# A change to a kernel

A Trainium2 kernel in raw Bass for eight cores. Each change is traced through the code before it is run; then its result is given, and at the end why.

## The inputs

From the reference program:

~~~python
D_MODEL = 1024
BATCH = 1
SEQ = 1024
DEPTH = 1
CHUNK = 64
LEFT_CHUNKS = 8
BAND = (LEFT_CHUNKS + 1) * CHUNK
REL_CLIP = 128
REL_TABLE = CHUNK + REL_CLIP
RWKV_HEAD_DIM = 64
RWKV_WIDTH = D_MODEL
RWKV_HEADS = RWKV_WIDTH // RWKV_HEAD_DIM
DECAY_LORA = 64
ICLR_LORA = 64
GATE_LORA = 160
RWKV_IN = 3 * RWKV_WIDTH + DECAY_LORA + ICLR_LORA + GATE_LORA
ATT_HEAD_DIM = 64
ATT_WIDTH = D_MODEL
ATT_HEADS = ATT_WIDTH // ATT_HEAD_DIM
IN_WIDTH = RWKV_IN + 3 * ATT_WIDTH + 2 * D_MODEL
MEM_TOKENS = 256
MEM_HEADS = 4
MEM_WIDTH = D_MODEL // 2
MEM_HEAD_DIM = MEM_WIDTH // MEM_HEADS
FFN_HIDDEN = ((8 * D_MODEL) // 3 + 255) // 256 * 256
NORM_EPS = 1e-6
GROUP_NORM_EPS = 64e-5
MASK_VALUE = -1e30
kernel_name = "hybrid_rwkv7_chunkattn_gated_block"
_drawn_inputs = setup_inputs
def setup_inputs(seed: int = 0) -> dict:
    key = jax.random.key(seed)
    ks = iter(jax.random.split(key, 48))
    def nrm(shape, scale):
        return jax.random.normal(next(ks), shape, jnp.float32) * scale
    def gain(width=D_MODEL):
        return 1.0 + nrm((DEPTH, width), 0.02)
    L = DEPTH
    return {
        "x": nrm((BATCH, SEQ, D_MODEL), 1.0),
        "mem": nrm((BATCH, MEM_TOKENS, D_MODEL), 1.0),
        "g_pre_mix": gain(),
        "g_post_mix": gain(),
        "w_in": nrm((L, D_MODEL, IN_WIDTH), D_MODEL ** -0.5),
        "shift_mix": jax.random.uniform(next(ks), (L, RWKV_IN), jnp.float32),
        "decay_base": jax.random.uniform(next(ks), (L, RWKV_WIDTH), jnp.float32, -6.0, -1.0),
        "decay_up": nrm((L, DECAY_LORA, RWKV_WIDTH), DECAY_LORA ** -0.5),
        "iclr_base": nrm((L, RWKV_WIDTH), 0.5),
        "iclr_up": nrm((L, ICLR_LORA, RWKV_WIDTH), ICLR_LORA ** -0.5),
        "gate_up": nrm((L, GATE_LORA, RWKV_WIDTH), GATE_LORA ** -0.5),
        "key_norm_scale": 0.85 + nrm((L, RWKV_WIDTH), 0.02),
        "key_iclr_scale": 1.0 + nrm((L, RWKV_WIDTH), 0.02),
        "bonus_scale": nrm((L, RWKV_HEADS, RWKV_HEAD_DIM), 0.1),
        "lnx_w": gain(RWKV_WIDTH),
        "lnx_b": nrm((L, RWKV_WIDTH), 0.02),
        "rel_bias": nrm((L, ATT_HEADS, REL_TABLE), 0.1),
        "w_branch_a": nrm((L, RWKV_WIDTH, D_MODEL), RWKV_WIDTH ** -0.5),
        "w_branch_b": nrm((L, ATT_WIDTH, D_MODEL), ATT_WIDTH ** -0.5),
        "w_out": nrm((L, D_MODEL, D_MODEL), D_MODEL ** -0.5),
        "g_pre_cross": gain(),
        "g_post_cross": gain(),
        "g_mem": gain(),
        "w_q_mem": nrm((L, D_MODEL, MEM_WIDTH), D_MODEL ** -0.5),
        "w_kv_mem": nrm((L, D_MODEL, 2 * MEM_WIDTH), D_MODEL ** -0.5),
        "w_o_mem": nrm((L, MEM_WIDTH, D_MODEL), MEM_WIDTH ** -0.5),
        "g_pre_ffn": gain(),
        "g_post_ffn": gain(),
        "w_ffn_in": nrm((L, D_MODEL, 2 * FFN_HIDDEN), D_MODEL ** -0.5),
        "w_ffn_out": nrm((L, FFN_HIDDEN, D_MODEL), FFN_HIDDEN ** -0.5),
    }
def setup_inputs(seed=0):
    import zlib
    import numpy as np
    out = dict(_drawn_inputs(seed))
    spreads = {}
    factors = {'g_post_mix': 3.771,
     'key_norm_scale': 3.572,
     'key_iclr_scale': 3.351,
     'lnx_w': 3.913,
     'lnx_b': 3.724,
     'rel_bias': 5.006,
     'g_pre_cross': 4.537,
     'g_post_cross': 12.656,
     'g_mem': 2.949,
     'g_pre_ffn': 3.923,
     'g_post_ffn': 26.455}
    for name, (base, spread) in spreads.items():
        noise = np.random.default_rng([zlib.crc32(name.encode()), seed]).standard_normal(out[name].shape)
        drawn = base * np.exp(spread * noise) if base else spread * noise
        out[name] = __import__('jax').numpy.asarray(drawn.astype(out[name].dtype))
    for name, factor in factors.items():
        out[name] = (out[name] * factor).astype(out[name].dtype)
    return out
~~~

## The kernel

This version passes the check below. Parts that the changes do not touch are left out, as marked.

~~~python
from contextlib import ExitStack
import numpy as np
import concourse.bass as bass
from concourse import mybir
F32 = mybir.dt.float32
F32R = mybir.dt.float32r
ALU = mybir.AluOpType
ACT = mybir.ActivationFunctionType
AX = mybir.AxisListType
P = 128
CORES = 8
D = 1024
# ... lines 13 to 16 left out
PAIRS = D // P
# ... lines 18 to 25 left out
BAND = BANDT * P
# ... lines 27 to 48 left out
C_BLK = C_RST + HALF
C_N = C_BLK + PER
(MIX_R, MIX_K, MIX_V, DEC_B, ICL_B, KNS, KIS, BON) = range(8)
PP = 8
Q_PRE = PAIRS * PP
Q_LORA = Q_PRE + KT
Q_MEM = Q_LORA + 3
Q_N = Q_MEM + KT
PAIR_BLOCKS = ("k", "v", "ak", "av", "r", "aq")
WHOLE_BLOCKS = ("r", "aq")
LORA_BLOCKS = 3
BLOCK_ORDER = [(name, i) for i in range(PAIRS) for name in PAIR_BLOCKS]
BLOCK_ORDER[1:1] = [("l0", 0)]
BLOCK_ORDER += [(f"{name}{h}", PAIRS) for name in ("mk", "mv") for h in range(MH)]
BLOCK_ORDER += [("l1", PAIRS), ("l2", PAIRS)]
BLOCKS = len(BLOCK_ORDER)
SPLIT_BLOCKS = [(name, i) for name, i in BLOCK_ORDER if name not in WHOLE_BLOCKS]
SPLIT_NAMES = {name for name, _ in SPLIT_BLOCKS}
RAWS, SPLITS = 2, 2
SQRT_SET, SIGMOID_SET, EXP_SET, SILU_SET = "sqrt_and_others", "sigmoid_and_others", "natural_log_exp_and_others", "silu_and_others"
# ... lines 69 to 87 stand in the diff
PLACES = {f"seq{n}": ["0"] for n in range(1, 15)}
PLACES.update({name: [ONE] for name in ("out", "bon", "r", "aq", "l1", "l2", "mk1", "mk3", "mv1", "mv3", "mV0", "mV1")})
PLACES.update({name: [X_] for name in ("k", "pT0", "pT1", "own", "kk", "TB", "TK", "D32", "ownF", "KE", "H", "mT0", "ga", "wb")})
PLACES.update({name: [T_] for name in ("A", "B", "v", "TQ", "X32", "F", "ownQ", "mT1", "gb")})
PLACES.update({name: [U_] for name in ("avT", "TV", "up0", "up1", "ak", "Y", "ownK", "QE", "mk0", "mk2", "mv0", "mv2")})
PLACES.update({name: ["0", ONE] for name in ("av", "l0")})
PLACES["sc"] = [U_, "0", ONE]
LATE_SPLITS = [SPLIT_BLOCKS.index((name, PAIRS)) for name in ("mk0", "mk1")]
INVERSE_OPS = 2 * B32 + 1
ITERATIONS = PAIRS + 2
def product_of(name):
    product = name.rstrip("0123456789")
    if product in PARTS:
        return product, name == f"{product}0", name == f"{product}{PARTS[product] - 1}"
    if name == "yv":
        return "Y", True, False
    return name, name != "Y", True
def steps_at(i, slot):
    scan, after = 1 <= i <= PAIRS, i >= 2
    found = PE_SCAN.get(slot, []) + PE_ATT.get(slot, []) if scan else []
    if i < PAIRS:
        found = found + (PE_UP if i else PE_UP_FIRST).get(slot, [])
    if i == PAIRS:
# ... lines 111 to 125 stand in the diff
        for slot in range(SLOTS):
            for name in steps_at(i, slot):
                product, _, last = product_of(name)
                if last:
                    for place in PLACES[product]:
                        at[place] = at.get(place, 0) + 1
                        counts[place, product, i] = at[place]
    return counts
class Env:
    def __init__(self, nc, ctx):
        self.nc, self.ctx = nc, ctx
    def sb(self, name, shape, dt=F32, ctx=None):
        return (ctx or self.ctx).enter_context(self.nc.sbuf_tensor(name, shape, dt))
    def sem(self, *names):
        found = [self.ctx.enter_context(self.nc.semaphore(n)) for n in names]
        return found if len(found) > 1 else found[0]
def hybrid_block(nc, a, out):
    with ExitStack() as ctx:
        e = Env(nc, ctx)
        e.d, e.out = a, out
# ... lines 146 to 174 left out
def norm_phase(e):
    nc, d = e.nc, e.d
    with ExitStack() as ctx:
        xb = e.sb("x_tok", [P, NT, D], ctx=ctx)
        junk = e.sb("squares", [P, D], ctx=ctx)
# ... lines 180 to 236 left out
            for g in range(2):
                for kt in range(KT):
                    vec.wait_ge(hi_made, g * KT + kt + 1)
                    nc.vector.scalar_tensor_tensor(out=e.lo[:, kt, cols(g)], in0=bank(kt), scalar=e.par[:, Q_PRE + kt:Q_PRE + kt + 1],
                                                   in1=e.hi[:, kt, cols(g)].bitcast(F32), op0=ALU.mult, op1=ALU.subtract).then_inc(lo_made, 1)
        @block.gpsimd
        def _(pool):
            for b in range(SPLITS):
                pool.wait_ge(e.w_high, b + 1)
                nc.gpsimd.tensor_tensor(e.w_lo[:, b], e.w_raw[:, b], e.w_hi[:, b].bitcast(F32), ALU.subtract).then_inc(e.w_low, 1)
        @block.tensor
        def _(pe):
            pe.wait_ge(e.const_in, 16)
            for g in range(2):
                pe.wait_ge(x_normed, 4 * g + 4)
                for kt in range(KT):
                    if g:
                        pe.wait_ge(lo_made, kt + 1)
                    for t in range(4):
# ... lines 256 to 269 stand in the diff
POOL_NEXT = {11: ["b"], 12: ["bt"], 13: ["kq"], 14: ["kp", "kt"], 15: ["rt"], 16: ["bias"]}
SKEW_AT = 3
def cleared_at(slot):
    done = sum(n for at, n in LEVELS_AT.items() if at < slot)
    return range(done, done + LEVELS_AT.get(slot, 0))
def mix_phase(e, mix):
    nc, d = e.nc, e.d
    sb = lambda name, shape, dt=F32: e.sb(name, shape, dt, mix)
    counts = count_products()
    raw, whi, wlo = e.w_raw, e.w_hi, e.w_lo
    lora, a = e.mem_k, e.mem_v
    lup = sb("lora_up", [P, P])
    om = sb("one_minus", [P, Q_N])
    kz, vz, L = (sb(n, [P, SEQ]) for n in ("k_cm", "v_cm", "decay"))
    dec, kk = e.sg[:, 0], e.sg[:, 1]
    kq, bt, kt_ = (sb(n, [P, SEQ]) for n in ("kq", "bt", "kt"))
    rz, rk = (e.sgate[:, n] for n in range(2))
    lam_own = sb("decay_own", [P, P])
    rt = sb("rt_own", [P, 2, P])
    lam = sb("chunk_decay", [P, 3, NC])
# ... lines 290 to 299 left out
    GT, H = (sb(n, [P, 2, NT, N]) for n in ("chunk_map", "chunk_add"))
    st = sb("state", [P, 2, N])
    kT, vT, mask = (sb(n, [P, BAND]) for n in ("att_k", "att_v", "att_mask"))
    pr, bias = (sb(n, [P, 2, BAND]) for n in ("probs", "bias"))
# ... lines 304 to 338 left out
    om_made, scaled, tanh_made, sg_made = e.sem("om_made", "scaled", "tanh_made", "sg_made")
    scanned, exps, sq_made, ln_made, root_made, am_made, products, dec_set = e.sem("scanned", "exps", "sq_made", "ln_made", "root_made", "am_made", "products", "dec_set")
    a_copied, start_in, inv, t_set, yv_mm = e.sem("a_copied", "inv_start_in", "inverse", "t_set", "yv_mm")
# ... lines 342 to 346 left out
    SCALED = [(name, i) for name, i in BLOCK_ORDER if name in ("l0", "l1", "l2", "k", "v", "r")]
# ... lines 348 to 363 left out
    def gate_unit(u):
        if u % GATE_RING < RAWS:
            return halves(raw[:, u % GATE_RING].rearrange("p k n -> p (k n)"))
        if u % GATE_RING == RAWS:
            return halves(kk)
        return halves(dec if u < GATE_RING else flat(bias[:]))
    def gate_unit_used(eng, u):
        name, n = ("ga", u) if u < PARTS["ga"] else ("gb", u - PARTS["ga"])
        if n == PARTS[name] - 1:
            product_done(eng, name, PAIRS)
        else:
            eng.wait_ge(g_used, u + 1 - (name == "gb"))
    b_homes = [vz[:], L[:], bt[:], kq[:], kt_[:], flat(bias[:]), flat(A_lane[:]), kz[:]]
# ... lines 377 to 382 left out
    def _(sp):
# ... lines 384 to 394 left out
        def load_b_unit(n):
            if n == 0:
                product_done(sp, "TK", PAIRS)
            elif n == B_UNITS - 2:
                sp.wait_ge(inv, INVERSE_OPS * PAIRS)
            elif n == B_UNITS - 1:
                product_done(sp, "mV1", PAIRS)
            sp.dma_start(halves(b_homes[n]), halves(d["mix_units"][GATE_UNITS + n])).then_inc(b_in[n], 16)
        for b in range(RAWS, BLOCKS):
            if BLOCK_ORDER[b] == ("mk0", PAIRS):
# ... lines 405 to 418 left out
        for n in range(B_UNITS):
            load_b_unit(n)
    @block.gpsimd
    def _(pool):
        tt = nc.gpsimd.tensor_tensor
        def split(n):
            if n < len(SPLIT_BLOCKS):
                pool.wait_ge(w_hi, n + 1)
                product_done(pool, *SPLIT_BLOCKS[n - SPLITS])
                tt(wlo[:, n % SPLITS], loaded(pool, *SPLIT_BLOCKS[n]), whi[:, n % SPLITS].bitcast(F32), ALU.subtract).then_inc(w_lo, 1)
        def split_after(name, i):
            n = split_of(name, i) + SPLITS
            if n not in LATE_SPLITS:
                split(n)
        def next_pair(name, i):
            if name == "bias":
                pool.wait_ge(bias_in, 16 * (i + 1))
                pool.wait_ge(mask_in, 16)
                tt(bias[:], bias[:], many(mask[:], 2), ALU.add).then_inc(bias_masked, 1)
            elif name == "b":
# ... lines 439 to 444 stand in the diff
            elif name == "bt":
                pool.wait_ge(products, made("b", i))
                pool.wait_ge(exps, 4 * i + 4)
                tt(bt[:], bt[:], L[:], ALU.mult).then_inc(products, 1)
            elif name == "kq":
                if i:
                    filled_with(pool, "TQ", i)
                tt(kq[:], kk, dec, ALU.mult).then_inc(products, 1)
            elif name == "kp":
                pool.wait_ge(am_made, i + 1)
                tt(kz[:], kz[:], a[:], ALU.mult).then_inc(products, 1)
            elif name == "kt":
                pool.wait_ge(products, made("kp", i))
                if i:
                    filled_with(pool, "TK", i)
                tt(kt_[:], kz[:], L[:], ALU.mult).then_inc(products, 1)
            elif name == "rt":
                taken_out(pool, "r", i)
                tt(rt[:, i % 2], rz, lam_own[:], ALU.mult).then_inc(products, 1)
        tt(e.h_own[:], e.hi[:, :, OWN - 1:].bitcast(F32), e.lo[:, :, OWN - 1:].bitcast(F32), ALU.add).then_inc(own_made, 1)
        for i in range(ITERATIONS):
            for slot in range(SLOTS):
                if i < PAIRS:
                    for name in POOL_NEXT.get(slot, ()):
                        next_pair(name, i)
                if (i, slot) == (PAIRS, 8):
                    for n in LATE_SPLITS:
# ... lines 472 to 479 stand in the diff
        def project(name, i, kts, spans):
            n = split_of(name, i)
            s = n % SPLITS
            places, banks = PLACES[name], banks_of(name)
            if kts[0] == 0:
                pe.wait_ge(w_lo, n + 1)
            for kt in kts:
                for b, cols in enumerate(spans):
                    to = banks[b][:, 0:cols.stop - cols.start]
                    mm(to, whi[:, s, kt], e.hi[:, kt, cols], start=kt == 0, stop=False)
                    mm(to, whi[:, s, kt], e.lo[:, kt, cols], start=False, stop=False)
                    last = mm(to, wlo[:, s, kt], e.hi[:, kt, cols], start=False, stop=kt == KT - 1)
                    if kt == KT - 1 and (len(places) > 1 or b == len(spans) - 1):
                        last.then_inc(filled[places[b] if len(places) > 1 else places[0]], 1)
        of_rows = [(c, j, h) for first in (0, 1) for c in range(NT) for j, h in ((0, first), (1, 1 - first))]
        of_quarters = [(c, j, h) for c in range(NT) for j in range(2) for h in range(2)]
        all_but_last = lambda order: [(c, j, h) for c, j, h in order if (c, h) != (NT - 1, 1)]
        crossed = ((0, 0), (1, 1), (0, 1), (1, 0))
        def step(name, i):
            product, first, _ = product_of(name)
            if first:
                for place in PLACES[product]:
                    if counts[place, product, i] > 1:
                        pe.wait_ge(emptied[place], counts[place, product, i] - 1)
            part = int(name[len(name.rstrip("0123456789")):] or 0)
            one = lambda n: mm(*n, start=True, stop=True, skip_group_check=True)
            banks = banks_of(product)
            done = filled[PLACES[product][0]]
            if product in ("ga", "gb"):
                u = part + (PARTS["ga"] if product == "gb" else 0)
# ... lines 510 to 514 left out
                last.then_inc(done if part == PARTS[product] - 1 else g_used, 1)
            elif product == "wb":
# ... lines 517 to 520 left out
                if part == PARTS[product] - 1:
                    last.then_inc(done, 1)
            elif product in PARTS:
                n = KT // PARTS[product]
                spans = {"k": hs, "v": hs}
                recent = [slice(SEQ - BAND, SEQ - BAND // 2), slice(SEQ - BAND // 2, SEQ)]
                project(product, i, range(n * part, n * part + n), spans.get(product, recent))
            elif name in ("r", "aq"):
# ... lines 529 to 536 left out
            elif name in ("l1", "l2"):
                project(name, i, range(KT), [slice(SEQ - RECENT, SEQ)])
            elif name in ("mT0", "mT1"):
# ... lines 540 to 544 left out
            elif name[:2] in ("mk", "mv"):
                taken_out(pe, "mT0", i)
                taken_out(pe, "mT1", i)
                project(name, i, range(KT), [mem_cols])
            elif name in ("mV0", "mV1"):
                taken_out(pe, "mv2", i)
                taken_out(pe, "mv3", i)
# ... lines 552 to 554 left out
            elif name in ("up0", "up1"):
# ... lines 556 to 560 left out
            elif name == "kk":
                pe.wait_ge(sq_made, i + 1)
                for h in range(2):
                    last = mm(banks[h], ones, kk[:, hs[h]], start=True, stop=True)
# ... lines 565 to 568 left out
            elif name == "avT":
                taken_out(pe, "av", i - 1)
# ... lines 571 to 573 left out
            elif name == "sc":
                taken_out(pe, "ak", i - 1)
                taken_out(pe, "aq", i - 1)
# ... lines 577 to 594 left out
            elif name in ("TV", "TB", "TQ", "TK"):
                src = {"TB": bt, "TK": kt_, "TQ": kq, "TV": vz}[name]
                if name == "TV":
# ... lines 598 to 603 left out
            elif name[:3] == "seq":
# ... lines 605 to 607 left out
                for j in range(2):
                    state = H[rows[j], 0, 0, :] if c == 1 else st[rows[j], c % 2, :]
                    last = one((banks[0][rows[j], 0:N], GT[rows[j], c % 2, c // 2, :], state))
                last.then_inc(done, 1)
            elif name == "yv":
# ... lines 613 to 618 left out
            elif name == "Y":
                pe.wait_ge(yv_mm, i - 1)
                taken_out(pe, "ownQ", i - 1)
                taken_out(pe, f"seq{NC - 2}", i)
# ... lines 623 to 625 left out
            elif name == "A":
# ... lines 627 to 644 left out
            elif name == "X32":
                taken_out(pe, "A", i)
                pe.wait_ge(t_set, 2 * i)
# ... lines 648 to 651 left out
            elif name == "D32":
# ... lines 653 to 658 left out
            elif name == "F":
                taken_out(pe, "D32", i)
                taken_out(pe, "TB", i)
# ... lines 662 to 664 left out
            elif name == "ownF":
# ... lines 666 to 669 left out
            elif name == "KE":
                taken_out(pe, "F", i)
# ... lines 672 to 676 left out
            elif name == "ownK":
                taken_out(pe, "ownF", i)
# ... lines 679 to 682 left out
            elif name == "ownQ":
                taken_out(pe, "ownF", i)
                taken_out(pe, "TQ", i)
# ... lines 686 to 689 left out
            elif name == "QE":
                taken_out(pe, "F", i)
                taken_out(pe, "TQ", i)
# ... lines 693 to 695 left out
            elif name == "H":
                taken_out(pe, "KE", i)
                taken_out(pe, "TV", i)
# ... lines 699 to 703 left out
        for i in range(ITERATIONS):
            for slot in range(SLOTS):
                for name in steps_at(i, slot):
                    step(name, i)
    @block.scalar
    def _(act):
        go = nc.scalar.activation
        def load_bias(i):
            act.wait_ge(e.bias_out, 16 * (i + 1))
            act.dma_start(bias[:], e.bias_d[2 * i:2 * i + 2].rearrange("h p c -> p h c")).then_inc(bias_in, 16)
        def split(n):
# ... lines 715 to 717 left out
        def split_after(name, i):
            n = split_of(name, i) + SPLITS
            if n not in LATE_SPLITS:
                split(n)
# ... lines 722 to 727 left out
        def last_pair(name, i):
            part = int(name[-1]) if name[-1].isdigit() else 0
            if name in ("exp0", "exp1"):
                act.wait_ge(top_made, i)
                go(pr[:, part], pr[:, part], ACT.Exp, bias=less_top[:, part:part + 1], accum_out=sums[:, part:part + 1]).then_inc(probs_made, 1)
# ... lines 733 to 747 left out
        def scan(name, i):
            place = PLACES[name][0]
            filled_with(act, name, i)
            if name == "A":
                for q in range(BLK):
                    part = slice(q * B32, (q + 1) * B32)
                    at_ = q % PER * B32
                    go(A32[part], by_chunk(two_of(name)[part])[:, :, at_:at_ + B32], ACT.Copy).then_inc(a_copied, 1)
            elif name in ("TV", "TB", "TQ", "TK"):
                dst = {"TB": Bm, "TK": Km, "TQ": Qm, "TV": Vm}[name]
                if name == "TV":
                    go(tile(e.v_own, i - 1), tile(two_of(name), NT - 1), ACT.Copy).then_inc(v_kept, 1)
                go(wide(dst), two_of(name), ACT.Copy).then_inc(emptied[place], 1)
            elif name == "D32":
                for odd in odd_rows:
                    done = go(T[odd, :, 0:B32], by_chunk(two_of(name)[odd])[:, :, 0:B32], ACT.Copy)
                done.then_inc(emptied[place], 1)
            elif name == "F":
                go(wide(FA), two_of(name), ACT.Copy).then_inc(emptied[place], 1)
            elif name == "ownF":
                go(FO[:], by_bank(two_of(name))[:, :, 0:C], ACT.Copy).then_inc(emptied[place], 1)
            elif name == "Y":
                go(by_bank(tile(e.y_tok, i - 2)), by_bank(two_of(name))[:, :, 0:N], ACT.Copy).then_inc(emptied[place], 1)
        def next_pair(name, i):
            if name == "bias":
# ... lines 773 to 777 left out
            elif name == "l0":
# ... lines 779 to 781 left out
                done.then_inc(scaled, 1)
                split_after(name, i)
                taken_out(act, name, i)
                go(lora[0:N, :], lora[0:N, :], ACT.Tanh).then_inc(tanh_made, 1)
            elif name in ("up0", "up1"):
# ... lines 787 to 792 left out
                go(L[:, hs[part]], banks_of(name)[0], ACT.Sigmoid, bias=param(i, DEC_B))
                go(a[:, hs[part]], banks_of(name)[1], ACT.Sigmoid, bias=param(i, ICL_B)).then_inc(emptied[U_], 1)
                if part and i + 1 < PAIRS:
                    load_lora_up(i + 1)
            elif name in ("k", "v"):
                filled_with(act, name, i)
                act.wait_ge(om_made, 1)
                if i:
                    if name == "k":
                        act.wait_ge(products, made("rk", i - 1))
                    else:
                        filled_with(act, "TV", i)
                for h in range(2):
                    done = go((kz if name == "k" else vz)[:, hs[h]], banks_of(name)[h], ACT.Copy, scale=less(i, MIX_K if name == "k" else MIX_V))
                done.then_inc(scaled, 1)
                split_after(name, i)
            elif name == "r":
                filled_with(act, name, i)
                go(rz, one_of(name)[:, 1:P + 1], ACT.Copy, scale=less(i, MIX_R)).then_inc(scaled, 1)
            elif name in ("ak", "av"):
                filled_with(act, name, i)
                for h in range(2):
                    done = go((kT if name == "ak" else vT)[:, h * BAND // 2:(h + 1) * BAND // 2], banks_of(name)[h][:, 0:BAND // 2], ACT.Copy)
                    if name == "av":
# ... lines 817 to 823 stand in the diff
            elif name == "exps":
                act.wait_ge(scanned, 2 * i + 2)
                if i == 0:
                    act.wait_ge(dec_set, 1)
                nc.scalar.preload_act_table_set(EXP_SET)
                L3, dec3 = by_chunk(L[:]), by_chunk(dec)
                go(lam[:, i % 3, :], L3[:, :, C - 1], ACT.Exp, scale=-EXP_HALF).then_inc(exps, 1)
                go(dec3[:, :, 1:], L3[:, :, 0:C - 1], ACT.Exp, scale=-EXP_HALF).then_inc(exps, 1)
                go(lam_own[:], L[:, OWN:], ACT.Exp, scale=-EXP_HALF).then_inc(exps, 1)
                act.wait_ge(exps, 4 * i + 3)
                go(L[:], L[:], ACT.Exp, scale=EXP_HALF).then_inc(exps, 1)
            elif name == "sq":
                taken_out(act, "k", i)
                go(kk, kz[:], ACT.Square, scale=param(i, KNS)).then_inc(sq_made, 1)
            elif name == "root":
                taken_out(act, "kk", i)
                go(kk, kk, ACT.Ln).then_inc(ln_made, 1)
                act.wait_ge(ln_made, i + 1)
                go(kk, kk, ACT.Exp, scale=-0.5).then_inc(root_made, 1)
            elif name == "am":
                act.wait_ge(products, made("b", i))
                go(a[:], a[:], ACT.Identity, scale=param(i, KIS), bias=less(i, KIS)).then_inc(am_made, 1)
        def memory(name, i):
            part = int(name[-1]) if name[-1].isdigit() else 0
            if name == "load":
# ... lines 849 to 851 left out
            elif name == "squares":
# ... lines 853 to 857 left out
            elif name == "root_of_mean":
# ... lines 859 to 861 left out
            elif name == "splits":
                for n in LATE_SPLITS:
                    split(n)
            elif name == "scaled":
# ... lines 866 to 868 left out
            elif name in ("mT0", "mT1"):
# ... lines 870 to 874 left out
            elif name in ("ga", "gb"):
                if name == "ga":
                    nc.scalar.preload_act_table_set(SIGMOID_SET)
                    act.wait_ge(products, made("rt", PAIRS - 1))
                filled_with(act, name, i)
                go(e.sg[:, ("ga", "gb").index(name)], two_of(name), ACT.Sigmoid).then_inc(emptied[PLACES[name][0]], 1)
            elif name in ("l1", "l2"):
                filled_with(act, name, i)
                go(e.sgate[:, part - 1], one_of(name)[:, P:2 * P], ACT.Copy, scale=om[:, Q_LORA + part:Q_LORA + part + 1]).then_inc(scaled, 1)
                taken_out(act, name, i)
                go(e.sgate[:, part - 1], e.sgate[:, part - 1], ACT.Sigmoid).then_inc(sg_made, 1)
            else:
                filled_with(act, name, i)
                n = HALF if name[:2] == "mV" else MEM
                dst = {"mk": e.mem_k, "mv": kz, "mV": e.mem_v}[name[:2]]
                go(dst[:, part * n:(part + 1) * n], one_of(name)[:, 0:n], ACT.Copy).then_inc(emptied[PLACES[name][0]], 1)
                if name[:2] != "mV":
                    split_after(name, i)
        nc.scalar.preload_act_table_set(SIGMOID_SET)
        load_lora_up(0)
# ... lines 895 to 905 stand in the diff
                    for name in ACT_ATT.get(slot, ()):
                        last_pair(name, i)
# ... lines 908 to 913 stand in the diff
    @block.vector
    def _(vec):
        tt, ts, stt = nc.vector.tensor_tensor, nc.vector.tensor_scalar, nc.vector.scalar_tensor_tensor
        def shift(dst, mix_, name, i):
            src = two_of(name)
            vec.wait_ge(scaled, scaled_to(name, i))
            upper = stt(out=dst[:, HALF:], in0=src[:, HALF - 1:SEQ - 1], scalar=mix_, in1=dst[:, HALF:], op0=ALU.mult, op1=ALU.add)
            if name == "l0":
                upper.then_inc(emptied[ONE], 1)
            stt(out=dst[:, 1:HALF], in0=src[:, 0:HALF - 1], scalar=mix_, in1=dst[:, 1:HALF], op0=ALU.mult, op1=ALU.add).then_inc(emptied[PLACES[name][0]], 1)
        def shift_own(dst, mix_, name, i):
            vec.wait_ge(scaled, scaled_to(name, i))
            first = 0 if name == "r" else P - 1
            stt(out=dst, in0=one_of(name)[:, first:first + P], scalar=mix_, in1=dst, op0=ALU.mult, op1=ALU.add).then_inc(emptied[ONE], 1)
        def state(name, i):
            c = int(name[3:])
            filled_with(vec, name, i)
            stt(out=st[:, (c + 1) % 2, :], in0=one_of(name)[:, 0:N], scalar=lam[:, (i - 2) % 3, c:c + 1], in1=H[:, c % 2, c // 2, :],
                op0=ALU.mult, op1=ALU.add).then_inc(emptied["0"], 1)
        def last_pair(name, i):
            if name == "sc":
                vec.wait_ge(bias_masked, i)
                filled_with(vec, name, i)
                for j, place in ((0, U_), (1, "0")):
                    b = BANKS_OF[place][0]
                    nc.vector.tensor_tensor_reduce(out=pr[:, j], in0=e.psum[:, b * HALF:b * HALF + BAND], in1=bias[:, j], scale=1.0, scalar=-3e38, op0=ALU.add, op1=ALU.max,
# ... lines 940 to 948 left out
        def next_pair(name, i):
            if name == "shift k":
                shift(kz, param(i, MIX_K), "k", i)
            elif name == "shift v":
                shift(vz, param(i, MIX_V), "v", i)
            elif name == "l0":
                shift(lora, e.par[:, Q_LORA:Q_LORA + 1], name, i)
            elif name == "r":
                shift_own(rz, param(i, MIX_R), name, i)
            elif name in ("scan0", "scan1"):
                n = int(name[4])
                taken_out(vec, f"up{n}", i)
                nc.vector.tensor_tensor_scan(L[:, hs[n]], e.consts[:, C_RST:C_RST + HALF], L[:, hs[n]], 0.0, ALU.mult, ALU.add).then_inc(scanned, 1)
            elif name == "kk":
                filled_with(vec, name, i)
                for h in range(2):
                    done = ts(kk[:, hs[h]], banks_of(name)[h], 1e-24, None, ALU.max)
                done.then_inc(emptied[X_], 1)
            elif name == "kk normed":
                vec.wait_ge(root_made, i + 1)
                stt(out=kk, in0=kz[:], scalar=param(i, KNS), in1=kk, op0=ALU.mult, op1=ALU.mult).then_inc(products, 1)
        def memory(name, i):
# ... lines 971 to 977 left out
            elif name in ("mT0", "mT1"):
# ... lines 979 to 984 left out
            elif name in ("l1", "l2"):
                shift_own(e.sgate[:, part - 1], e.par[:, Q_LORA + part:Q_LORA + part + 1], name, i)
        def levels(i, slot):
            n = INVERSE_OPS * (i - 1)
            if slot == 2:
                vec.wait_ge(start_in, 16 * i)
            for s in cleared_at(slot):
# ... lines 992 to 998 left out
        def scan(name, i):
# ... lines 1000 to 1002 left out
                stt(out=rk, in0=rz, scalar=param(i - 1, BON), in1=kz[:, OWN:], op0=ALU.mult, op1=ALU.mult).then_inc(products, 1)
            elif name == "A":
                vec.wait_ge(a_copied, BLK * i)
                nc.vector.tensor_copy(AT[:], by_chunk(two_of(name))[:, :, B32:C]).then_inc(emptied[T_], 1)
                by_lane = A32[:].rearrange("p n (j x) -> p j x n", x=1).broadcast_to([P, B32, 2, NB])
                nc.vector.transpose(A_lane[:].rearrange("p j i -> p i j"), by_lane).then_inc(inv, 1)
            elif name == "B":
                filled_with(vec, name, i)
                tt(Bs[:], by_chunk(two_of(name)), many(const(C_LOW, C), NB), ALU.mult).then_inc(emptied[T_], 1)
            elif name == "own":
                filled_with(vec, name, i)
                upto = const(C_UPEQ, C).rearrange("p (j a t) -> p j a t", j=1, a=1).broadcast_to([P, 2, 2, C])
                src = two_of(name).rearrange("p (j a t) -> p j a t", j=2, t=C)[:, :, 0:2]
                tt(own[:], src, upto, ALU.mult).then_inc(emptied[X_], 1)
            elif name == "blocks":
                if i > 1:
                    vec.wait_ge(t_set, 2 * (i - 1))
                vec.wait_ge(inv, n + INVERSE_OPS - 2)
                nc.vector.transpose(T32[:].rearrange("p (c m) -> p c m", m=B32), T_lane[:].rearrange("p i c -> p c i")).then_inc(inv, 1)
                vec.wait_ge(inv, n + INVERSE_OPS - 1)
# ... lines 1023 to 1028 stand in the diff
                ts(X32[:], by_chunk(two_of(name))[:, :, 0:B32], -1.0, None, ALU.mult).then_inc(emptied[T_], 1)
            elif name == "KE":
                filled_with(vec, name, i)
                taken_out(vec, "TK", i)
                tt(by_head(Km), by_head(Km), two_of(name).rearrange("p (j c k) -> p j c k", j=2, k=N), ALU.subtract).then_inc(emptied[X_], 1)
            elif name == "ownK":
                filled_with(vec, name, i)
                tt(Kr[:], own[:, :, 1], by_bank(two_of(name))[:, :, 0:C], ALU.subtract).then_inc(emptied[U_], 1)
            elif name == "ownQ":
                filled_with(vec, name, i)
                tt(Gr[:], by_bank(rt[:, (i - 1) % 2]), by_bank(two_of(name))[:, :, 0:C], ALU.subtract).then_inc(emptied[T_], 1)
            elif name == "QE":
                filled_with(vec, name, i)
                tt(GT[:].rearrange("p h c k -> p (h c) k"), many(const(C_EYE, N), NB), by_chunk(two_of(name)), ALU.subtract).then_inc(emptied[U_], 1)
            elif name == "H":
                filled_with(vec, name, i)
                scale = lam[:, (i - 1) % 3].rearrange("p (c h k) -> p h c k", h=2, k=1).broadcast_to([P, 2, NT, N])
                tt(H[:], two_of(name).rearrange("p (h c k) -> p h c k", h=2, k=N), scale, ALU.mult).then_inc(emptied[X_], 1)
        ts(om[:], e.par[:], -1.0, 1.0, ALU.mult, ALU.add).then_inc(om_made, 1)
        nc.vector.memset(by_chunk(dec)[:, :, 0], 1.0).then_inc(dec_set, 1)
        vec.wait_ge(om_made, 1)
        for i in range(ITERATIONS):
            for slot in range(SLOTS):
                states = [name for name in steps_at(i, slot) if name[:3] == "seq"]
# ... lines 1053 to 1068 stand in the diff
                if 1 <= i <= PAIRS:
                    for name in VEC_ATT.get(slot, ()):
                        last_pair(name, i)
                for name in of_next:
                    next_pair(name, i)
                if i == PAIRS:
                    for name in VEC_MEMORY.get(slot, ()):
# ... lines 1076 to 1081 stand in the diff
LAST = {name: FIRST[name] + k for name, k in UNITS}
N_UNITS = sum(k for _, k in UNITS)
FFN_UNITS = (FIRST["f0g"], FIRST["fd"])
RING, SPLIT_RING = 9, 4
WHOLE = ("co",)
SPLIT_UNITS = [u for name, k in UNITS if name not in WHOLE for u in range(FIRST[name], FIRST[name] + k)]
WHOLE_UNITS = [u for name, k in UNITS if name in WHOLE for u in range(FIRST[name], FIRST[name] + k)]
def splits_after():
    after = {}
    for k, u in enumerate(SPLIT_UNITS):
        if k >= SPLIT_RING:
            used = max([SPLIT_UNITS[k - SPLIT_RING]] + [w for w in WHOLE_UNITS if w <= u - RING])
            after.setdefault(used, []).append(k)
    return after
SPLITS_AFTER = splits_after()
(ROW_LNW, ROW_LNB, ROW_POST_MIX, ROW_PRE_CROSS, ROW_POST_CROSS, ROW_PRE_FFN, ROW_POST_FFN) = range(7)
GAIN_ROWS, ROW_PLACES = 7, 5
NORM_ROWS = [n % ROW_PLACES for n in (ROW_POST_MIX, ROW_PRE_CROSS, ROW_POST_CROSS, ROW_PRE_FFN, ROW_POST_FFN)]
GN_STEPS = ["sum", "mean", "center", "square", "var", "ms", "rs", "scale", "gain", "add"]
def tail_phase(e):
    nc, d = e.nc, e.d
    with ExitStack() as ctx:
# ... lines 1104 to 1248 left out
        def _(act):
# ... lines 1250 to 1253 left out
            def split(k):
# ... lines 1255 to 1259 left out
            def used(name):
                for u in range(FIRST[name], LAST[name]):
                    for k in SPLITS_AFTER.get(u, ()):
                        split(k)
# ... lines 1264 to 1268 left out
            def root(n):
# ... lines 1270 to 1280 left out
            for k in range(SPLIT_RING):
                split(k)
# ... lines 1283 to 1293 left out
            root(0)
            act.wait_ge(x_made, 1)
            squares_of(1, x[:])
            root(1)
# ... lines 1298 to 1305 left out
            for h in range(MH):
                go(pr[:, h], span(6, D)[:, h * MEM:(h + 1) * MEM], ACT.Exp, bias=sm[:, 1, h:h + 1], accum_out=sm[:, 2, h:h + 1]).then_inc(s_exp, 1)
# ... lines 1308 to 1315 left out
            root(2)
            act.wait_ge(x_made, 2)
            squares_of(3, x[:])
            root(3)
# ... lines 1320 to 1337 left out
            root(4)
        @block.vector
        def _(vec):
            tt, ts, stt = nc.vector.tensor_tensor, nc.vector.tensor_scalar, nc.vector.scalar_tensor_tensor
            def split(k):
# ... lines 1343 to 1346 left out
            def used(name, n=None):
                for u in range(FIRST[name], LAST[name]) if n is None else [FIRST[name] + n]:
                    for k in SPLITS_AFTER.get(u, ()):
                        split(k)
# ... lines 1351 to 1366 left out
            def normed(n):
# ... lines 1368 to 1400 left out
            for k in range(SPLIT_RING):
                split(k)
# ... lines 1403 to 1420 left out
            normed(1)
# ... lines 1422 to 1435 left out
            normed(3)
# ... lines 1437 to 1487 left out
def lay_out(i):
# ... lines 1489 to 1493 left out
    aq, ak, av = (blocks_of(cols(base + n * D, D)) for n in range(3))
    lora = np.zeros((D, LORA_BLOCKS * P), win.dtype)
    lora[:, 0:288] = cols(3 * D, 288)
    by_name = {"k": k, "r": r, "v": v, "ak": ak, "av": av, "aq": aq}
# ... lines 1498 to 1536 left out
~~~

## The check

Each version is built for the chip and then run in the instruction-level simulator with its race detector on. The run must end, and the outputs must be finite and agree with the reference within bounds. A version can fail by a data race, a semaphore race, a deadlock, NaN or inf, wrong values, a read of memory that it has not written, or a refusal by the build. The simulator fills memory that was never written with NaN and refuses most reads of bytes that still belong to an earlier tile.

## Change 1, to the kernel above

~~~diff
--- before.py
+++ after.py
@@ -69,19 +69,21 @@
 SLOTS = 18
 PE_SCAN = {0: ["A"], 2: ["B"], 4: ["TV"], 7: ["own"], 9: ["TB"], 10: ["TQ"], 11: ["TK"], 12: ["X32"], 13: ["D32"], 14: ["F", "ownF"], 15: ["KE", "ownK", "ownQ"], 16: ["QE", "H"]}
 PE_ATT = {1: ["sc"], 3: ["avT"], 5: ["pT0"], 6: ["pT1"], 7: ["out"], 8: ["bon"]}
-PE_STATE = {2 + n: [f"seq{n + 1}"] for n in range(10)}
-PE_STATE.update({12: ["seq11", "seq12"], 13: ["yv", "seq13", "seq14"]})
+PE_STATE = {2: ["seq1"], 12: ["yv", "Y"]}
+PE_STATE.update({3 + n: [f"seq{2 * n + 2}", f"seq{2 * n + 3}"] for n in range(4)})
+PE_STATE.update({7 + n: [f"seq{10 + n}"] for n in range(5)})
 PE_NEXT = {n: [f"k{2 * n}", f"k{2 * n + 1}"] for n in range(4)}
 PE_NEXT.update({4 + n: [f"v{2 * n}", f"v{2 * n + 1}"] for n in range(4)})
 PE_NEXT.update({8 + n: [f"ak{n}"] for n in range(4)})
 PE_NEXT.update({12: ["r"], 13: ["aq"]})
 PE_NEXT.update({14 + n: [f"av{n}"] for n in range(4)})
 PE_UP, PE_UP_FIRST = {5: ["up0"], 6: ["up1"], 8: ["kk"]}, {4: ["l0"], 6: ["up0"], 7: ["up1"], 8: ["kk"]}
-PE_MEMORY = {8: ["mT0", "mT1"], 10: ["mk0", "mk1"], 11: ["mk2", "mk3"], 12: ["mv0", "mv1"], 14: ["mv2", "mv3"], 15: ["mV0"], 16: ["mV1"], 17: ["l1", "l2"]}
+PE_MEMORY = {8: ["mT0", "mT1"], 10: ["mk0", "mk1"], 11: ["mk2", "mk3"], 12: ["mv0", "mv1"], 13: ["mv2", "mv3"], 15: ["mV0"], 16: ["mV1"], 17: ["l1", "l2"]}
 PE_GATES = {n: [f"ga{2 * n}", f"ga{2 * n + 1}"] for n in range(4)}
 PE_GATES.update({4 + n: [f"gb{2 * n}", f"gb{2 * n + 1}"] for n in range(4)})
-PE_LAST = {n: [f"wb{n}"] for n in range(14)}
-PE_LAST.update({13: ["wb13", "wb14", "wb15"]})
+PE_LAST = {n: [f"wb{n}"] for n in range(3)}
+PE_LAST.update({3 + n: [f"wb{2 * n + 3}", f"wb{2 * n + 4}"] for n in range(4)})
+PE_LAST.update({7 + n: [f"wb{11 + n}"] for n in range(5)})
 PARTS = {"k": 8, "v": 8, "ak": 4, "av": 4, "ga": 8, "gb": 8, "wb": 16}
 GATE_UNITS, GATE_RING, B_UNITS = 16, 4, 8
 ONE, X_, T_, U_ = "1", "X", "T", "U"
@@ -111,15 +113,9 @@
         found = found + PE_MEMORY.get(slot, [])
     state = PE_STATE.get(slot, []) if after else []
     filler = (PE_NEXT if i < PAIRS else PE_GATES if i == PAIRS else PE_LAST).get(slot, [])
-    if slot == 12:
-        return state[:1] + filler + state[1:] + found
-    if slot == 13:
-        return state[:2] + filler + found + state[2:]
-    if slot == 14:
-        return filler + (["Y"] if after else []) + found
-    if slot > 14:
-        return filler + found
-    return state + found + filler
+    if slot > 11:
+        return filler + state + found
+    return state[:1] + found + filler[:1] + state[1:] + filler[1:]
 def count_products():
     at, counts = {}, {}
     for i in range(ITERATIONS):
@@ -256,14 +252,14 @@
                         last = nc.tensor.transpose(bank(kt)[:, t * P:(t + 1) * P], xb[:, 4 * g + t, kt * P:(kt + 1) * P], e.ident)
                     last.then_inc(transposed, 1)
 PRODUCTS = ["kk", "b", "bt", "kq", "kp", "kt", "rt", "rk"]
-ACT_SCAN = {0: ["A"], 4: ["TV"], 9: ["TB"], 10: ["TQ"], 11: ["TK"], 14: ["F", "ownF"]}
+ACT_SCAN = {0: ["A"], 4: ["TV"], 9: ["TB"], 10: ["TQ"], 11: ["TK"], 14: ["D32", "F", "ownF"]}
 ACT_ATT = {1: ["exp0", "exp1"], 2: ["scale0", "scale1"], 3: ["avT"], 5: ["pT0"], 6: ["pT1"], 7: ["out"], 8: ["bon"]}
-ACT_NEXT = {3: ["k"], 4: ["bias"], 5: ["up0"], 6: ["up1", "sq"], 7: ["v"], 8: ["exps"], 9: ["root"], 11: ["ak"], 12: ["start", "r"], 13: ["am", "aq"], 17: ["av"]}
+ACT_NEXT = {3: ["k"], 4: ["bias"], 5: ["up0"], 6: ["up1", "sq"], 7: ["v"], 8: ["exps"], 9: ["root"], 11: ["ak"], 12: ["start", "r"], 13: ["aq"], 14: ["am", "split"], 17: ["av"]}
 ACT_FIRST = {**ACT_NEXT, 4: ["l0"], 5: [], 6: ["up0", "sq"], 7: ["up1", "v"], 8: [], 9: ["exps", "root"]}
-ACT_MEMORY = {0: ["load"], 2: ["squares"], 3: ["root_of_mean"], 4: ["ga"], 5: ["scaled"], 8: ["gb", "mT0", "mT1", "splits"], 10: ["mk0", "mk1"], 11: ["mk2", "mk3"], 12: ["mv0", "mv1"], 14: ["mv2", "mv3"], 15: ["mV0"], 16: ["mV1"], 17: ["l1", "l2"]}
+ACT_MEMORY = {0: ["load"], 2: ["squares"], 3: ["root_of_mean"], 4: ["ga"], 5: ["scaled"], 8: ["gb", "mT0", "mT1", "splits"], 10: ["mk0", "mk1"], 11: ["mk2", "mk3"], 12: ["mv0", "mv1"], 13: ["mv2", "mv3"], 15: ["mV0"], 16: ["mV1"], 17: ["l1", "l2"]}
 VEC_SCAN = {0: ["rk"], 1: ["A"], 2: ["B"], 7: ["own"], 11: ["blocks"], 12: ["X32"], 15: ["KE", "ownK", "ownQ"], 16: ["QE", "H"]}
 VEC_ATT = {1: ["sc"], 3: ["sums"]}
-VEC_NEXT = {4: ["shift k"], 6: ["scan0"], 7: ["scan1"], 8: ["shift v", "kk"], 10: ["kk normed"], 12: ["r"]}
+VEC_NEXT = {4: ["shift k"], 6: ["scan0"], 7: ["scan1"], 8: ["shift v", "kk"], 12: ["r"]}
 VEC_FIRST = {**VEC_NEXT, 4: ["l0", "shift k"], 6: [], 7: ["scan0"], 8: ["scan1", "shift v", "kk"]}
 VEC_MEMORY = {3: ["mean"], 4: ["factor"], 8: ["mT0", "mT1"], 17: ["l1", "l2"]}
 LEVELS_AT = {2: 3, 3: 4, 4: 4, 5: 3, 6: 4, 7: 4, 8: 1, 9: 4, 10: 4}
@@ -439,6 +435,7 @@
                 pool.wait_ge(products, made("kk", i))
                 taken_out(pool, "up1", i)
                 if i:
+                    pool.wait_ge(t_set, 2 * i)
                     filled_with(pool, "TB", i)
                     filled_with(pool, "own", i)
                 tt(bt[:], kk, a[:], ALU.mult).then_inc(products, 1)
@@ -472,8 +469,10 @@
                         split(n)
                 for name in steps_at(i, slot):
                     product, _, last = product_of(name)
-                    if last and product in SPLIT_NAMES:
+                    if last and product in SPLIT_NAMES and product != "ak":
                         split_after(product, i)
+                if slot == 15 and i < PAIRS:
+                    split_after("ak", i)
     @block.tensor
     def _(pe):
         mm, tr = nc.tensor.matmul, nc.tensor.transpose
@@ -817,7 +816,10 @@
                         done.then_inc(emptied[PLACES[name][h]], 1)
                 if name == "ak":
                     done.then_inc(emptied[U_], 1)
-                split_after(name, i)
+                else:
+                    split_after(name, i)
+            elif name == "split":
+                split_after("ak", i)
             elif name == "aq":
                 filled_with(act, name, i)
                 go(qT[:], one_of(name)[:, 1:P + 1], ACT.Copy, scale=float(N) ** -0.5).then_inc(emptied[ONE], 1)
@@ -895,11 +897,6 @@
         load_bias(0)
         for i in range(ITERATIONS):
             for slot in range(SLOTS):
-                if slot == 14:
-                    if 1 <= i <= PAIRS:
-                        scan("D32", i)
-                    if i >= 2:
-                        scan("Y", i)
                 if 1 <= i <= PAIRS:
                     for name in ACT_SCAN.get(slot, ()):
                         scan(name, i)
@@ -908,6 +905,8 @@
                 if i < PAIRS:
                     for name in (ACT_NEXT if i else ACT_FIRST).get(slot, ()):
                         next_pair(name, i)
+                if slot == 12 and i >= 2:
+                    scan("Y", i)
                 if i == PAIRS:
                     for name in ACT_MEMORY.get(slot, ()):
                         memory(name, i)
@@ -1023,6 +1022,7 @@
                 filled_with(vec, "out", i)
                 for j in range(2):
                     on_diagonals(nc.vector, j).then_inc(t_set, 1)
+            elif name == "transposed":
                 nc.vector.transpose(TT32[:].rearrange("p (n i) -> p n i", i=B32), T32[:].rearrange("p (j n) -> p n j", n=NB)).then_inc(inv, 1)
             elif name == "X32":
                 filled_with(vec, name, i)
@@ -1053,16 +1053,16 @@
                 of_scan = VEC_SCAN.get(slot, ()) if 1 <= i <= PAIRS else ()
                 of_next = (VEC_NEXT if i else VEC_FIRST).get(slot, ()) if i < PAIRS else ()
                 if slot == 12:
-                    for name in states[:1]:
-                        state(name, i)
+                    if of_scan:
+                        scan("transposed", i)
                     for name in of_next:
                         next_pair(name, i)
-                    for name in states[1:]:
-                        state(name, i)
                     for name in of_scan:
                         scan(name, i)
+                    if i < PAIRS:
+                        next_pair("kk normed", i)
                     continue
-                for name in states:
+                for name in states[:1]:
                     state(name, i)
                 for name in of_scan:
                     scan(name, i)
@@ -1076,6 +1076,8 @@
                         memory(name, i)
                 if 1 <= i <= PAIRS:
                     levels(i, slot)
+                for name in states[1:]:
+                    state(name, i)
 UNITS = [("wa", 8), ("wo", 8), ("cq", 4), ("co", 4)]
 UNITS += [(f"f{n}{s}", 4) for n in range(FFN // FN) for s in "gu"] + [("fd", FFT)]
 FIRST = {name: sum(k for _, k in UNITS[:n]) for n, (name, _) in enumerate(UNITS)}
~~~

### Trace

1. The diff in order.
- `PE_STATE`: seq1..seq14 move to slots 2..11, and `yv`, `Y` to slot 12 (places "0" and U).
- `PE_MEMORY`, `ACT_MEMORY`: mv2, mv3 move from slot 14 to 13 (U, "1").
- `PE_LAST`: wb0..wb15 are spread over slots 0..11 (X).
- `steps_at`: new merge order, which feeds the counts of `count_products` and the Pool and Vector walks.
- `ACT_SCAN`: D32 joins slot 14. Y runs on ACT at slot 12.
- `ACT_NEXT`: `am` moves to 14, with a new `split`. `VEC_NEXT`: `kk normed` leaves slot 10.
- Pool `b` gains `pool.wait_ge(t_set, 2 * i)`. The split after `ak` moves to Pool slot 15 and ACT slot 14.
- Vector: `transposed` is cut from `blocks`; slot 12 is reordered; second states run after `levels`.

2. Is every product still issued exactly once? PE_STATE: slot 2 seq1; slots 3..6 give (2,3),(4,5),(6,7),(8,9); slots 7..11 give 10..14. wb: 0,1,2; then (3,4),(5,6),(7,8),(9,10); then 11..15. That is 14 and 16 products. Slot 3 at middle i yields seq2, avT, k6, seq3, k7; at i=PAIRS seq2, avT, ga6, seq3, ga7; at PAIRS+1 seq2, wb3, seq3, wb4. At i=0 slot 4: l0, v0, v1, so l0 still precedes v. Complete.

3. Can PE and Vector wait on each other through place "0"? PE waits `emptied[place]` at count-1. sc fills U, "0", "1" at slot 1 and Vector empties "0" in the same slot, before seq1 at slot 2. Vector slot 3 runs seq2, sums, levels, seq3; slot 4 runs seq4, shift k, levels, seq5. shift k needs k7, which PE issues after seq3, already emptied. scan0 at slot 6 needs up0, which PE issues in slot 5 before seq7. Vector's seq7 ends slot 5, ahead of scan0. Slot 7 has only seq10 as state, then own, scan1. seq14 is Vector's first work in slot 11. No cycle here.

4. Is the state ring safe? seq c reads `st[rows[j], c % 2]` and Vector writes `st[:, (c + 1) % 2]` after `filled_with(vec, name, i)`. That fill means seq c-1, reader of the same half, has ended, since the Trainium skill's TensorE page states that MATMULs complete in program order. seq13 writes half 0 and seq14 half 1. `lam[:, (i - 2) % 3]` differs from the `i % 3` that exps writes. H and GT are rewritten only at slot 16. The ring stays ordered.

5. Y at slot 12: are inputs and place ready? PE issues r, yv, Y, X32. U held ak (filled in slot 11, emptied by ACT slot 11), and yv, as first, waits for that. Y waits `taken_out(pe, f"seq{NC - 2}", i)`, which is seq14 with 16 chunks, emptied at Vector slot 11. Gr and Kr of pair i-1 are not replaced until slot 15. ACT empties Y at slot 12, after start and r. The next U user is ownK, which waits for it. At PAIRS+1 the ACT test `slot == 12 and i >= 2` still holds. The lines of yv are left out, but its place is protected by the printed wait.

6. Memory pair, i=PAIRS. PE slot 12: yv, Y, X32, mv0, mv1; slot 13: D32, mv2, mv3. ACT slot 12: Y, then mv0, mv1 with their splits, which feed mv2 and mv3. mv2 needs U empty after mv0: done. mv3 needs "1" after mv1: done. ACT then takes mv2, mv3 and D32 at 14, and F waits for D32. D32 needs X32 emptied by Vector slot 12, and that Vector slot waits on nothing from ACT at this i. mv writes kz, whose last readers before that are mT0 and mT1 at slot 8. mV0 at 15 comes later. The orders agree.

7. Vector slot 12, 1 <= i < PAIRS: transposed, r, X32, kk normed. transposed reads T32. Its producer is covered because `vec.wait_ge(inv, n + INVERSE_OPS - 1)` stays in `blocks`, earlier on the same queue. The Trainium skill on VectorE warns that program order alone does not protect such a read; here the semaphore does. TT32's old readers precede out(i), waited in `blocks`. Its inv increment stays number 65 of the pair. PE's wait on TT32 lies in left-out lines; count and meaning of inv are unchanged. r waits for ACT's scaling, which waits PE r, the first step of PE slot 12; for its place that needs only bon emptied. X32 needs t_set and A.

8. Does late `kk normed` close a loop? Pool `b` at slot 11 waits for kk, then `t_set`, TB, own. Pool would stall there before an ak split at slot 11, but that split has moved to 15. ACT slot 11 takes ak without splitting; slot 12 start, r, Y; slot 13 aq; slot 14 D32, F, ownF, then am (waits b), split. None of PE slots 12..14 needs this pair's Pool products: TB, TQ, TK read the previous ones and were issued. kk normed needs X32 only by queue order. start's wait is left out; if it is on the finished inverse, transposed is first in Vector slot 12 and waits for nothing. Pool kp waits am, then kt, rt, and split at 15 waits ACT's high part from slot 14. No loop.

9. Split order. `split_after("ak", i)` makes n = k(i+1), the av call makes v(i+1). Pool order is 15 then 17; ACT 14 then 17; both ascending. At i=0 l0 shifts nothing here. k(i+1)'s raw half is freed by r, PE slot 12, before ACT slot 14. At i=PAIRS-1 n is mk0, in LATE_SPLITS, so both skip it. ACT_FIRST inherits slot 14. Consistent.

10. `products` is raised by Pool and Vector. kk(i) follows rk(i-1) on Vector; b waits for kk; Pool makes the rest before rk. The order kk, b, bt, kq, kp, kt, rt, rk is unchanged. `t_set` reaches 2*i only with both increments of pair i, and Pool's new wait only adds order. kz is read by kk normed before kp changes it, through b and am. The buffer is safe.

11. Places at the end of a pair: av needs "0" (seq14, slot 11) and "1" (aq, ACT 13), and aq needs r emptied in Vector slot 12. X goes TK, D32, ownF, KE, H; T goes TQ, X32, F, ownQ. No bank gets two users, and no operand kind or allocation is new.

12. The riskiest changes are `kk normed` behind X32 with Pool stalled on it, and the early Y, closed by the seq14 wait and ACT's slot 12 copy. What remains open is in the left-out waits of start and TT32. No fault was found, so a pass is the forecast.

Verdict before the run: it passes the check (chance of passing: 85 in 100).

### Result

The version passed the check.

## Why change 1 passed

A near version deadlocked:

~~~text
DeadlockException: Deadlock detected!
simulate(): machine quiescent with 10 timeline(s) still parked — deadlock:
  Core 0: ACT waits for PE, PE waits for ACT.
  Core 0: ACT is stuck at I-7210 (Activation, kernel.py:767): placeT_filled (Sem132) is 13 and must be >= 14. PE I-2257 (Matmult, kernel.py:506) would add 1, but comes 51 instructions after I-2200, where PE is stuck; 44 more instructions would add to it.
  Core 0: PE is stuck at I-2200 (EventSemaphore, just before kernel.py:490): place0_emptied (Sem134) is 18 and must be >= 19. ACT I-7222 (Activation, kernel.py:816) would add 1, but comes 7 instructions after I-7210, where ACT is stuck; 110 more instructions would add to it.
[cut]
~~~

From that version to this one (the hunks that bear on the fault; 6 others are left out):

~~~diff
--- before.py
+++ after.py
@@ -70,6 +70,7 @@
 PE_SCAN = {0: ["A"], 2: ["B"], 4: ["TV"], 7: ["own"], 9: ["TB"], 10: ["TQ"], 11: ["TK"], 12: ["X32"], 13: ["D32"], 14: ["F", "ownF"], 15: ["KE", "ownK", "ownQ"], 16: ["QE", "H"]}
 PE_ATT = {1: ["sc"], 3: ["avT"], 5: ["pT0"], 6: ["pT1"], 7: ["out"], 8: ["bon"]}
-PE_STATE = {2 + n: [f"seq{n + 1}"] for n in range(10)}
-PE_STATE.update({12: ["seq11", "seq12"], 13: ["seq13"], 14: ["yv", "seq14"], 15: ["Y"]})
+PE_STATE = {2: ["seq1"], 12: ["yv", "Y"]}
+PE_STATE.update({3 + n: [f"seq{2 * n + 2}", f"seq{2 * n + 3}"] for n in range(4)})
+PE_STATE.update({7 + n: [f"seq{10 + n}"] for n in range(5)})
 PE_NEXT = {n: [f"k{2 * n}", f"k{2 * n + 1}"] for n in range(4)}
 PE_NEXT.update({4 + n: [f"v{2 * n}", f"v{2 * n + 1}"] for n in range(4)})
@@ -112,11 +114,7 @@
     state = PE_STATE.get(slot, []) if after else []
     filler = (PE_NEXT if i < PAIRS else PE_GATES if i == PAIRS else PE_LAST).get(slot, [])
-    if slot == 12:
-        return state[:1] + filler + found + state[1:]
-    if slot == 13:
-        return filler + found + state
-    if slot > 13:
+    if slot > 11:
         return filler + state + found
-    return state + found + filler
+    return state[:1] + found + filler[:1] + state[1:] + filler[1:]
 def count_products():
     at, counts = {}, {}
~~~

It holds because the last state product of place "0" is issued before `av` claims that place. By the code, `count_products` numbers a product at its last part, while `step` waits at its first part for `counts[place, product, i] - 1`. `av0` stands in slot 14 but `av` is numbered at `av3` in slot 17. Every "0" product in between must therefore already be issued when `av0` waits.

In the passing version `PE_STATE.update({7 + n: ...})` puts `seq14` in slot 11. At i = 2, place "0" counts 2 after the first iteration, 4 after the second, 5 after `sc`, 18 after `seq13`, 19 after `seq14` and 20 after `av`.

The near version had `14: ["yv", "seq14"]` with `filler + state + found`. Its `av0` came first and waited for 19 while `seq14` stood behind it on PE. The message shows exactly 18 against 19. It names an ACT increment, but that is `av`'s own emptying, number 20 by the code. The missing 19 is Vector's after `seq14`.

ACT's `placeT_filled` of 14 is `F` at i = 2, which PE issues later. The kernel before the change was protected by `seq14` in slot 13.

On a chip. No chip run of this version is shown, and a pass in the simulator leaves that open.

The trace in hindsight. Step 11 decided it: "av needs "0" (seq14, slot 11)". Step 3 supports it with Vector's order. Step 12 ranked `kk normed` and the early Y as riskiest and did not name this place, whose order the near run shows to be fatal.

Step 5 is false where it says "The next U user is ownK": at i = PAIRS it is `mv0`, in slot 12 itself, as step 6 has it. Its "U held ak" also fails there: at i = PAIRS no `ak` is issued, and `mk2` of slot 11 held U, emptied by ACT in slot 11.

Step 7's claim that PE `r` "needs only bon emptied", the number 65, step 5's yv, step 8's `start` and step 10's `rk` order rest partly on lines left out. The pass settles for the simulator the doubts about `start` and `TT32`.

To carry over. When products are moved between slots in this kernel, check that nothing sharing a place is issued between the first and last part of a multi-part product. The count is taken at the last part but waited for at the first.
